# A change to a kernel

A Trainium2 kernel in raw Bass. Each change is traced through the code before it is run; then its result is given, and at the end why.

## The inputs

From the reference program:

~~~python
D_MODEL = 1024
BATCH = 1
SEQ = 256
DEPTH = 2
N_MEM = 256
A_HEADS = 4
A_QK_DIM = 64
A_V_DIM = 2 * A_QK_DIM
A_QK_COLS = A_HEADS * 2 * A_QK_DIM
A_WIDTH = A_HEADS * A_V_DIM
POOL_WINDOWS = (2, 4, 8, 16)
POOL_GROUPS = len(POOL_WINDOWS)
POOL_GROUP_DIM = (D_MODEL // 2) // POOL_GROUPS
POOL_WIDTH = POOL_GROUPS * POOL_GROUP_DIM
EVEN_IN = 2 * A_QK_COLS + A_WIDTH + POOL_WIDTH
EVEN_MIX = A_WIDTH + POOL_WIDTH
CONV_WIDTH = 3
CONV_DIM = D_MODEL
X_HEADS = 4
X_HEAD_DIM = D_MODEL // X_HEADS
D_FF = 4 * D_MODEL
REL_BUCKETS = 32
REL_MAX_EXACT = REL_BUCKETS // 2
REL_MAX_DIST = 128
Q_BLOCK = 128
N_EVEN = (DEPTH + 1) // 2
N_ODD = DEPTH // 2
EPS = 1e-6
DEPTH_2 = 1
FOX_HEADS = 8
FOX_HEAD_DIM = 64
FOX_WIDTH = FOX_HEADS * FOX_HEAD_DIM
RET_HEADS = 4
RET_HEAD_DIM = 128
RET_WIDTH = RET_HEADS * RET_HEAD_DIM
MIX_WIDTH = FOX_WIDTH + RET_WIDTH
D_FF_2 = 4 * D_MODEL
RET_CHUNK = 128
ROPE_BASE = 10000.0
N_MOD = 6
IN_COLS = 4 * FOX_WIDTH + FOX_HEADS + 4 * RET_WIDTH
def setup_inputs(seed=0):
    out = dict(first_inputs(seed))
    for name, value in second_inputs(seed + 1).items():
        if name != "x":
            out[name + "_2"] = value
    return out
def setup_inputs(seed=0):
    import zlib
    import numpy as np
    out = dict(_drawn_inputs(seed))
    spreads = {}
    factors = {'mem_norm_g': 8.0,
     'norm_xattn_g': 8.0,
     'final_norm_g': 2.728,
     'lambda_q1': 8.0,
     'subln_g': 4.621,
     'q_norm_gain_2': 8.0,
     'k_norm_gain_2': 8.0,
     'fox_out_gain_2': 30.102,
     'ret_out_gain_2': 27.244}
    for name, (base, spread) in spreads.items():
        noise = np.random.default_rng([zlib.crc32(name.encode()), seed]).standard_normal(out[name].shape)
        drawn = base * np.exp(spread * noise) if base else spread * noise
        out[name] = __import__('jax').numpy.asarray(drawn.astype(out[name].dtype))
    for name, factor in factors.items():
        out[name] = (out[name] * factor).astype(out[name].dtype)
    return out
~~~

## The kernel

This version passes the check below. Parts that the changes do not touch are left out, as marked.

~~~python
from contextlib import ExitStack
import math
import numpy as np
import concourse.bass as bass
from concourse import mybir
F32 = mybir.dt.float32
F32R = mybir.dt.float32r
BF16 = mybir.dt.bfloat16
ALU = mybir.AluOpType
ACT = mybir.ActivationFunctionType
AX_X = mybir.AxisListType.X
P = 128
D = 1024
S = 256
T = S // P
KC = D // P
NB = 512
HC = KC // 2
# ... lines 19 to 35 left out
SECTIONS = [
    ("l0_u", _blocks("ab_in", [3])),
    ("l0_q", _blocks("ab_in", [0])),
    ("l0_k", _blocks("ab_in", [1])),
# ... lines 40 to 42 left out
    ("kv1a", _blocks("wkv1", [0])),
    ("q0", _blocks("wq0", [0, 1])),
    ("o0", _blocks("wo0", [0, 1])),
    ("kv1b", _blocks("wkv1", [1])),
    ("mlp0", _mlp("w1_0", "w2_0")),
    ("kv1c", _blocks("wkv1", [2])),
    ("conv", _blocks("conv_in", [2, 4, 0, 3, 5, 1])),
# ... lines 50 to 65 left out
UNIT = {}
UNITS = []
NAME = []
for _name, _list in SECTIONS:
    UNIT[_name] = len(UNITS)
# ... lines 71 to 73 left out
NH = 2 * NU
# ... lines 75 to 88 left out
NORMS = ["mix0", "mem", "x0", "mlp0", "mix1", "x1", "mlp1", "mix2", "mlp2"]
STATS = NORMS[:7] + ["final"] + NORMS[7:]
GAINS = ["mix0", "mem", "x0", "mlp0", "mix1", "x1", "mlp1", "final"]
# ... lines 92 to 97 left out
    def at(self, label):
        return self.sem, self.value[label]
    def up(self, label):
        assert self.order[self.raised] == label, (self.order[self.raised], label)
        self.raised += 1
        return self.sem, 1
# ... lines 104 to 133 left out
for _name, _n in (("subln", 1), ("pool_scale", 4), ("conv", 24), ("qg", 1), ("kg", 1), ("foxg", 4),
# ... lines 135 to 142 left out
def program(nc, ctx, d, out):
# ... lines 144 to 147 left out
    def signal(name, labels):
        return Signal(sem(name), labels)
# ... lines 150 to 156 left out
    with nc.sbuf_tensor("mt", [P, KC, 2, S], F32R) as mt:
        mt_hi, mt_lo = mt[:, :, 0, :], mt[:, :, 1, :]
    late = sb("late", [P, 4096])
    key_scale = late[:, 0:S]
# ... lines 161 to 191 left out
    def cut(ap, a):
        return ap.rearrange("p (a b) -> p a b", a=a)
# ... lines 194 to 197 left out
    q_t, k_t, v_nat = w(0, 4, S), w(1024, 4, S), w(2048, T, NB)
# ... lines 199 to 236 left out
    gated = w(5120, 2 * T, NB)
    mod_dram = nc.dram_tensor("mod_rows", (48, P), F32, kind="Internal").ap()
    def mod_row(n):
        return bass.AP(tensor=mod_dram.tensor, offset=n * D, ap=[[0, P], [1, D]])
    row_dram = nc.dram_tensor("bias_row_store", (4, 384), F32, kind="Internal").ap()
    rows_dram = nc.dram_tensor("bias_rows", (4, P, 384), F32, kind="Internal").ap()
    landed = [sem(f"half_landed{n}") for n in range(RING)]
    chunk_landed = [sem(f"first_chunks_landed{n}") for n in range(HC)]
    hi_ready, lo_ready = sem("hi_ready"), sem("lo_ready")
    half_used = sem("half_used")
    filled = [sem(f"bank_filled{n}") for n in range(8)]
    freed = [sem(f"bank_freed{n}") for n in range(8)]
    ada_landed, ada_used = sem("ada_landed"), sem("ada_used")
    loads = (["x0", "x1", "ident", "mem", "consts", "rel", "lam", "pool", "bias", "c", "ff", "const2", "decay",
              "scale_m", "shift_m", "gate_m", "scale_f", "shift_f", "gate_f"]
             + ["gain_" + g for g in GAINS])
    loaded = {name: sem("loaded_" + name) for name in loads}
    bias_stored, out_stored = sem("bias_stored"), sem("out_stored")
    stat_tiles = [(n, t) for n in STATS for t in range(T)]
    norm_tiles = [(n, t) for n in NORMS for t in range(T)]
    EARLY = [("mix0", t) for t in range(T)] + [("mem", t) for t in range(T)]
    SQ_ORDER = []
    for _n in STATS:
        if _n not in ("final", "mix2"):
            SQ_ORDER += [(_n, t, b) for t in range(T) for b in range(2)]
    ROOT_ORDER = [(n, t) for n, t, b in SQ_ORDER if b == 1]
    squares = signal("squares_summed", SQ_ORDER)
    mean_done = signal("mean_done", [x for x in ROOT_ORDER if x[0] != "mlp2"])
# ... lines 265 to 270 stand in the diff
    pad_set = sem("pad_set")
    vec_step, act_step = sem("vector_step"), sem("scalar_step")
    set_up = sem("constants_set")
    bias_masked = signal("bias_masked", [0, 1])
    pool_y_ready = signal("pool_y_ready", [0, 1])
    YT = [("pool", 0), ("pool", 1), ("conv", 0), ("conv", 1)]
    yt_ready = signal("yt_ready", YT)
    yt_hi_ready = signal("yt_hi_ready", YT[0:2] + [("diff", 0), ("diff", 1)] + [("x0", hd) for hd in range(4)] + YT[2:4]
                         + [("x1", hd) for hd in range(4)]
                         + [("mixed", x, t) for x in ("fo", "ro") for t in range(T)])
    lam_sums, lam_exp, lam_ready = (signal("lambda_sums", [0, 1]), signal("lambda_exp", [0, 1]),
                                    signal("lambda_ready", [0]))
    GROUPS = [(name, g) for name in ("d", "x0", "x1") for g in range(4)]
    shift_ready = signal("shift_ready", GROUPS)
    diff_exp = signal("diff_exp", range(4))
    probs_ready = signal("probs_ready", GROUPS)
    diff_squared, diff_mean = signal("diff_squared", range(2)), signal("diff_mean", range(2))
    diff_eps, diff_root = signal("diff_eps", range(2)), signal("diff_root", range(2))
    subln_ready = signal("subln_ready", [0])
    c_ready = signal("c_ready", [0])
    mod_ready = signal("mod_ready", [0, 1])
    conv_z, conv_y_ready = signal("conv_z", [0, 1]), signal("conv_y", [0, 1])
    ff_hi_ready, ff_ready = signal("ff_hi", [0]), signal("ff_ready", [0])
    b_col_ready, gk_ready = signal("forget_column", [0]), signal("gain_column", [0])
    BY_HALF = [(t, b) for t in range(T) for b in range(2)]
    FINAL_SQ = [("h", 0, 0), ("g", 0, 0), ("h", 0, 1), ("g", 0, 1), ("h", 1, 0), ("g", 1, 0), ("h", 1, 1), ("g", 1, 1)]
    fin_sq = signal("final_squares", FINAL_SQ)
    hg_ready = signal("gained", [(0, 0), (0, 1), (1, 0), (1, 1)])
# ... lines 299 to 319 left out
    decayed = signal("decayed", [(a, k) for a in range(4) for k in range(2)])
    gate_ready = signal("gate_ready", [(x, t) for x in ("fo", "ro") for t in range(T)])
    mixed = signal("mixed", [(x, t) for x in ("fo", "ro") for t in range(T)])
    mlp2_scaled = signal("mlp2_scaled", BY_HALF)
    HIDDEN = [(m, j, c) for m in range(3) for j in range(4) for c in range(2)]
    BY_TILE = [(1, 0, 0), (2, 0, 0)]
    hid_hi = signal("hidden_hi", [x for x in HIDDEN if x not in BY_TILE])
    hid_sq = signal("hidden_square", [y for x in HIDDEN for y in
                                      ([x + (t,) for t in range(T)] if x in BY_TILE else [x])])
    hid_ready = signal("hidden_ready", [x for x in HIDDEN if x not in BY_TILE])
    hid_relu = signal("hidden_relu", [x + (t,) for x in BY_TILE for t in range(T)])
    hid_hi_tile = signal("hidden_hi_tile", [x + (t,) for x in BY_TILE for t in range(T)])
    gated_done = signal("gated_done", [(x, t, n) for x in ("out2", "mlp2") for t in range(T) for n in range(2)])
    fills = {}
    claims = [0] * 8
    fill_count = [0] * 8
    def fill(label):
        return fills[label][1]
    def read(label):
        n, _, k = fills[label]
        return freed[n], k
    def free(label):
        return freed[fills[label][0]], 1
    def bank(label):
        return ps[:, fills[label][0], :]
    def turn_bank(t, j):
        return 4 + 2 * (T - 1 - t) + j
    MERGED = []
# ... lines 348 to 354 stand in the diff
    low_kept = signal("low_kept", [(u, n) for u in MERGED for n in range(2)])
    ADA_AT = [(0, 1), (0, 2), (1, 0), (1, 1), (1, 2), (2, 1), (2, 2), (3, 1)]
    QUERIES = [UNIT[n] + a for n in ("q0", "q1") for a in range(2)]
    block = ctx.enter_context(nc.Block())
    @block.tensor
    def _(pe):
        XT, YT_, MT = (xt_hi, xt_lo, xt), (yt_hi, yt_lo), (mt_hi, mt_lo, mt)
        def claim(n, label):
            if claims[n]:
                pe.wait_ge(freed[n], claims[n])
            claims[n] += 1
            fills[label] = (n, None, claims[n])
            return ps[:, n, :]
        def filled_by(mm, label):
            n, _, k = fills[label]
            fill_count[n] += 1
            fills[label] = (n, (filled[n], fill_count[n]), k)
            mm.then_inc(filled[n], 1)
        def used(mm, u, b, label=None):
            p = POS[(u, b)]
            mm.then_inc(half_used, 1)
            if label is not None:
                n, _, k = fills[label]
                fills[label] = (n, (half_used, p + 1), k)
        def need(u, b):
            pe.wait_ge(lo_ready, split_count(POS[(u, b)]))
        def wait_all(waits):
            for wait in waits:
                pe.wait_ge(*wait)
        def unit_w(u, x, banks, waits=((), ()), hooks={}):
            for b in range(2):
                slot = POS[(u, b)] % RING
                for j in range(4):
                    if (b, j) in hooks:
                        hooks[b, j]()
                    if j == 0:
                        need(u, b)
                        wait_all(waits[b])
                    if b == 0 and j % 2 == 0:
                        claim(banks[j // 2], ("u", u, j // 2))
                    o = ps[:, banks[j // 2], (j % 2) * S:(j % 2 + 1) * S]
                    for k in range(HC):
                        c = b * HC + k
                        for n, (xs, ws) in enumerate(((x[0], hi), (x[0], lo), (x[1], hi))):
                            mm = pe.matmul(o, ws[:, slot, k, j * P:(j + 1) * P], xs[:, c, :],
                                           start=(c == 0 and n == 0 and j % 2 == 0),
                                           stop=(c == KC - 1 and n == 2), skip_group_check=True)
                    if b == 1 and j == 1:
                        filled_by(mm, ("u", u, 0))
                used(mm, u, b, ("u", u, 1) if b else None)
        def unit_m(u, x, banks, waits=((), ()), hooks={}):
            def upper(b, j):
                if b == 0:
                    claim(banks[j], ("u", u, j))
                for k in range(HC):
                    mm = pe.matmul(ps[:, banks[j], :], hi[:, POS[(u, b)] % RING, k, j * P:(j + 1) * P],
                                   flat(x[2][:, b * HC + k]), start=(b == 0 and k == 0),
                                   stop=(b == 1 and k == HC - 1), skip_group_check=True)
                return mm
            def lower(b, j):
                for k in range(HC):
                    mm = pe.matmul(ps[:, banks[j], 0:S], lo[:, POS[(u, b)] % RING, k, j * P:(j + 1) * P],
                                   x[0][:, b * HC + k, :], start=False, stop=False, skip_group_check=True)
                return mm
            for b, parts in ((0, (upper, lower)), (1, (lower, upper))):
                for part in parts:
                    for j in range(4):
                        if part is parts[0]:
                            if j == 0:
                                need(u, b)
                                wait_all(waits[b])
                        if part is upper and (b, j) in hooks:
                            hooks[b, j]()
                        mm = part(b, j)
                        if b == 1 and part is upper and j < 3:
                            filled_by(mm, ("u", u, j))
                used(mm, u, b, ("u", u, 3) if b else None)
        def tile_half(u, b, x, t, n, first, last, hooks={}, key=None, lower=None):
            slot = POS[(u, b)] % RING
            for k in range(HC):
                if key + (k,) in hooks:
                    hooks[key + (k,)]()
# ... lines 437 to 444 left out
        def unit_x(u, x, banks, norm=None, hooks={}):
            for t in range(T):
                for b in range(2):
                    if (t, b) in hooks:
                        hooks[t, b]()
# ... lines 450 to 453 left out
                    if b == 0:
                        claim(banks[t], ("u", u, t))
                    mm = tile_half(u, b, x, t, banks[t], b == 0, b == 1, hooks, (t, b),
# ... lines 457 to 461 left out
        def pair(u, waits=((), ()), hooks={}, first=True, last=True):
            for n in range(2):
                need(u + n, 0)
                wait_all(waits[0])
                for t in range(T):
                    if (0, n, t) in hooks:
                        hooks[0, n, t]()
                    if first:
                        claim(2 * t + n, ("pair", u, n, t))
                    mm = tile_half(u + n, 0, YT_, t, 2 * t + n, first, False, hooks, (0, n, t))
                used(mm, u + n, 0)
            for t in range(T):
                for n in range(2):
# ... lines 475 to 477 left out
                    if (1, n, t) in hooks:
                        hooks[1, n, t]()
                    mm = tile_half(u + n, 1, YT_, t, 2 * t + n, False, last, hooks, (1, n, t))
# ... lines 481 to 486 left out
        def transposes(n, t):
            pe.wait_ge(*normed.at((n, t)))
            for j in range(2):
                o = claim(turn_bank(t, j), (n, t, j))
# ... lines 491 to 494 left out
        def transposes_by_half(n, t):
            for j in range(2):
                pe.wait_ge(*rows_ready.at((n, t, j)))
                o = claim(turn_bank(t, j), (n, t, j))
# ... lines 499 to 510 left out
        def turn_probs(grp, e, heads, tiles, part=0, n=6):
            o = claim(n, ("t", grp, part))
# ... lines 513 to 515 left out
        def mod_turn(n, b):
            def run():
                pe.wait_ge(*mod_ready.at(n))
                o = claim(b, ("mod", n))
                filled_by(pe.transpose(o[0:24, 0:P], mod[:, 24 * n:24 * n + 24], ident[:, :]), ("mod", n))
            return run
        def bias_rows():
            pe.wait_ge(loaded["rel"], 32)
            o = claim(3, "bias_row")
            filled_by(pe.matmul(o[0:4, 0:384], rel[0:BUCKETS, :], bucket_m[0:BUCKETS, :], start=True, stop=True),
                      "bias_row")
        def first_rows(t):
            pe.wait_ge(loaded[f"x{t}"], 16)
            for n in range(HC):
                o = claim(4 + n, ("mix0", n)) if t == 0 else ps[:, 4 + n, :]
# ... lines 531 to 533 left out
                                      ident[:, :])
                if t == T - 1:
                    filled_by(mm, ("mix0", n))
        def first_unit(u):
            def product(xs, ws, b, k, c, t, start, stop):
                return pe.matmul(ps[:, t, :], xs[:, c, t * P:(t + 1) * P], ws[:, POS[(u, b)], k, :], start=start,
                                 stop=stop, skip_group_check=True)
            for c in range(KC):
                b, k = c // HC, c % HC
                if c == 0:
                    pe.wait_ge(*x_hi.at(0))
                    pe.wait_ge(hi_ready, 1)
                    for t in range(T):
                        claim(t, ("u", u, t))
                        product(xt_hi, hi, b, k, c, t, True, False)
                pe.wait_ge(lo_ready, c + 1)
                if c % 2 == 0:
                    pe.wait_ge(*read(("mix0", c // 2)))
                for t in range(T):
                    if c > 0:
                        product(xt_hi, hi, b, k, c, t, False, False)
                    product(xt_hi, lo, b, k, c, t, False, False)
                    mm = product(xt_lo, hi, b, k, c, t, False, c == KC - 1)
                    if c == KC - 1 and t == 0:
                        filled_by(mm, ("u", u, 0))
                if k == HC - 1:
                    used(mm, u, b, ("u", u, 1) if b else None)
        def zero_products(n):
# ... lines 562 to 568 stand in the diff
                mm = pe.matmul(o[:, t * P:(t + 1) * P], rstd[:, c:c + 1].to_broadcast((P, P)), ident[:, :],
                               start=True, stop=True, skip_group_check=True)
            filled_by(mm, "key_scale")
        pe.wait_ge(zeroed, 1)
        zero_products(9)
        pe.wait_ge(loaded["ident"], 16)
        first_rows(0)
        pe.wait_ge(loaded["gain_mix0"], 16)
        o = claim(3, "gain_col")
        filled_by(pe.transpose(o[:, 0:KC], gain_rows, ident[0:KC, 0:KC]), "gain_col")
        first_rows(1)
        zero_products(3)
# ... lines 581 to 587 stand in the diff
            n = g // 2
            if g % 2 == 0:
                claim(4 + n, ("pool_t", n))
            for t, ts in ((0, slice(0, P + POOL_REACH)), (1, slice(P, S))):
                mm = pe.matmul(ps[:, 4 + n, (g % 2) * S + ts.start:(g % 2) * S + ts.stop],
                               u_nat[:, t, g * P:(g + 1) * P], pool_m[:, t, g, ts], start=(t == 0), stop=(t == T - 1),
                               skip_group_check=True)
            if g % 2 == 1:
                filled_by(mm, ("pool_t", n))
        def pooled():
            for g in range(4):
                n = g // 2
                if g % 2 == 0:
                    pe.wait_ge(*read(("pool_t", n)))
                    claim(6 + n, ("pool_y", n))
                mm = pe.matmul(ps[:, 6 + n, (g % 2) * S:(g % 2 + 1) * S], pool_w[:, g, :], pool_t[:, g, :],
                               start=True, stop=True, skip_group_check=True)
                if g % 2 == 1:
                    filled_by(mm, ("pool_y", n))
        unit_x(UNIT["l0_v"], XT, (2, 3),
# ... lines 608 to 613 stand in the diff
                nk = P * (qt + 1)
                for s in range(2):
                    o = claim(4 + s, ("s", ("d", g), s))
                    r = slice(64 * s, 64 * s + 64)
                    for a in range(2):
                        mm = pe.matmul(o[:, a * S:a * S + nk], q_t[r, 2 * hg + a, qt * P:(qt + 1) * P],
                                       k_t[r, 2 * hg + a, 0:nk], start=True, stop=True, skip_group_check=True)
                    filled_by(mm, ("s", ("d", g), s))
            return run
        def diff_turn(g):
            def run():
                pe.wait_ge(*probs_ready.at(("d", g)))
                turn_probs(("d", g), cut(hn[:, g % 2, 0:2 * S], 2), range(2), range(g % 2 + 1))
            return run
        def diff_values(g):
            def run():
                hg, qt = g // 2, g % 2
                if g == 0:
                    evicted(UNIT["l0_v"])
                pe.wait_ge(*read(("t", ("d", g), 0)))
                if qt == 0:
                    claim(7, ("o", ("d", hg)))
                for a in range(2):
                    for kt in range(qt + 1):
                        mm = pe.matmul(ps[:, 7, qt * S + a * P:qt * S + (a + 1) * P],
                                       a_t[:, g % 2, a * (qt + 1) + kt, :],
                                       v_nat[:, kt, (2 * hg + a) * P:(2 * hg + a + 1) * P],
# ... lines 641 to 644 left out
        def diff_rows_turned(hg):
            def run():
                pe.wait_ge(*read(("o", ("d", hg))))
                o = claim(4 + hg, ("do", hg))
# ... lines 649 to 656 left out
        unit_w(kv0, MT, (0, 1), split("mem"), {(0, 2): diff_scores(1), (1, 1): diff_turn(0)})
        unit_w(kv0 + 1, MT, (2, 3), hooks={(0, 0): diff_scores(2), (0, 1): diff_values(0), (0, 2): diff_turn(1),
                                           (1, 0): diff_scores(3), (1, 1): diff_values(1), (1, 3): diff_turn(2)})
        unit_x(kv0 + 2, MT, (0, 1), hooks={(0, 1): diff_values(2), (0, 1, 2): diff_turn(3), (1, 0, 1): diff_values(3),
                                           (1, 1): diff_rows_turned(0)})
        unit_x(kv0 + 3, MT, (2, 3), hooks={(0, 1): diff_rows_turned(1)})
        pair(UNIT["l0_out"], ((yt_ready.at(("pool", 1)),), (read(("do", 0)), read(("do", 1)))))
        def cross(x):
# ... lines 665 to 667 left out
            def scores(hd):
                for n in range(2):
                    pe.wait_ge(*read(("u", u + hd // 2, 2 * (hd % 2) + n)))
                o = claim(4 + hd % 2, ("s", (x, hd)))
# ... lines 672 to 677 left out
            def turns(hd):
                pe.wait_ge(*probs_ready.at((x, hd)))
                e = cut(hn[:, hd // 2, (hd % 2) * NB:(hd % 2 + 1) * NB], 2)
                o = claim(6 + hd % 2, ("t", (x, hd)))
# ... lines 682 to 686 left out
            def values(hd):
                pe.wait_ge(*read(("t", (x, hd))))
                n = 6 + hd % 2 if hd < 2 else 4 + hd % 2
                o = claim(n, ("o", (x, hd)))
# ... lines 691 to 702 left out
            unit_m(u, XT, (6, 7, 4, 5), split(x))
            unit_m(u + 1, XT, (2, 3, 0, 1), hooks={(0, 3): both(scores, 0, 1), (1, 0): both(turns, 0, 1),
                                                   (1, 3): both(values, 0, 1)})
            scores(2)
            hooks = {(0, 0, 0, 1): lambda: scores(3), (0, 1, 0): both(turns, 2, 3), (0, 1, 1): both(values, 2, 3)}
            waits = ((read(("o", (x, 0))), read(("o", (x, 1)))), None)
            return uo, waits, hooks, x
        def cross_out(x, more={}):
            uo, waits, hooks, _ = cross(x)
# ... lines 712 to 715 left out
            pair(uo, (waits[0], ()), {**hooks, (1, 0, 0): late_heads, **more})
        def mlp(m, n, by_tile=False, late={}):
            u0 = UNIT[f"mlp{m}"]
            def hidden_turned(t):
                pe.wait_ge(*hid_sq.at((m, 0, 0, t)))
                o = claim(4 + t, ("hid", m, t))
# ... lines 722 to 724 left out
            for j in range(4):
                u = u0 + 4 * j
                w0, w1 = ((hid_ready.at((m, j, c)),) if (m, j, c) not in BY_TILE else None for c in range(2))
                if j == 0 and by_tile:
# ... lines 729 to 731 left out
                    unit_x(u, XT, (0, 1), n, transposes_late)
                    unit_m(u + 1, XT, (2, 3, 6, 7), hooks={(0, 2): lambda: hidden_turned(1)})
                    w0 = (read(("hid", m, 0)), read(("hid", m, 1)))
                elif j == 0:
                    unit_m(u, XT, range(4, 8), split(n))
                    unit_m(u + 1, XT, range(4, 8))
                else:
                    unit_m(u, XT, range(4, 8))
                    unit_m(u + 1, XT, range(4, 8))
                pair(u + 2, (w0, w1), late if j == 3 else {}, first=(j == 0), last=(j == 3))
        pair_late = (1, 1, 1, 2)
        def filler_w(name, n):
            unit_m(UNIT[name], MT, range(4), hooks={(0, 2): turn(n)[0], (0, 3): turn(n)[1]})
        def filler_x(name, n):
            unit_x(UNIT[name], MT, (0, 1), hooks={(0, 1): turn(n)[0], (1, 0): turn(n)[1]})
        filler_w("kv1a", "x0")
        cross_out("x0")
        filler_w("kv1b", "mlp0")
        mlp(0, "mlp0")
        filler_x("kv1c", "mix1")
        for n in range(6):
            unit_m(UNIT["conv"] + n, XT, (2, 3, 0, 1) if n % 2 == 0 else range(4, 8),
                   split("mix1") if n == 0 else ((), ()), {(1, 0): mod_turn(0, 3)} if n == 3 else {})
        pair(UNIT["conv_out"], ((yt_ready.at(("conv", 0)),), (yt_ready.at(("conv", 1)),)))
# ... lines 756 to 758 left out
        unit_x(UNIT["fk"], XT, (0, 1), "mix2", {(1, 0): lambda: transposes_by_half("mix2", 1)})
        pe.wait_ge(*ff_ready.at(0))
        pe.wait_ge(pad_set, 2)
        o = claim(4, "ff")
# ... lines 763 to 767 left out
        def forget_turned():
            pe.wait_ge(*lf_step.at("l"))
            o = claim(5, "lf")
# ... lines 771 to 773 left out
        def forget_sums():
            pe.wait_ge(loaded["const2"], 16)
            pe.wait_ge(*read("lf"))
            o = claim(6, "cum")
            lf0, lf1 = lf_nat[:, 0:8], lf_nat[:, 8:16]
            pe.matmul(o[:, 0:8], tri_m, lf0, start=True, stop=True, skip_group_check=True)
            pe.matmul(o[:, 8:16], tri_m[:, P - 1:P].to_broadcast((P, P)), lf0, start=True, stop=False, skip_group_check=True)
            filled_by(pe.matmul(o[:, 8:16], tri_m, lf1, start=False, stop=True, skip_group_check=True), "cum")
        unit_x(UNIT["fq"], XT, (2, 3), hooks={(1, 0, 1): forget_turned, (1, 1): forget_sums})
        def aug_turned(x, src, t, b):
            def run():
# ... lines 785 to 789 left out
                for i in range(2):
                    o = claim(b + i, ("aug", x, t, i))
# ... lines 792 to 795 left out
        unit_x(UNIT["fv"], XT, (0, 1), hooks={(0, 1): aug_turned("fk", k_aug, 0, 4), (1, 0): aug_turned("fk", k_aug, 1, 6),
                                              (1, 1): aug_turned("fq", q_aug, 0, 4)})
        aug_turned("fq", q_aug, 1, 6)()
        def fox_scores(g, b):
            qt, heads = (0, range(4 * g, 4 * g + 4)) if g < 2 else (1, range(2 * (g - 2), 2 * (g - 2) + 2))
            nk = P * (qt + 1)
            def run():
# ... lines 803 to 806 left out
                o = claim(b, ("fs", g))
# ... lines 808 to 820 left out
        unit_x(UNIT["rq"], XT, (2, 3), hooks={(0, 0): together(fox_scores(0, 4), fox_scores(1, 5)),
                                              (0, 1): together(fox_scores(2, 6), fox_scores(3, 7)),
                                              (1, 1): together(fox_scores(4, 4), fox_scores(5, 5))})
        def fox_turned(n, b):
            def run():
                for g in ((0, 1) if n < 2 else (2 + n - 2,)):
                    pe.wait_ge(*read(("fs", g)))
                o = claim(b, ("et", n))
# ... lines 829 to 837 left out
        def fox_values(qt, b):
            def run():
# ... lines 840 to 843 left out
                o = claim(b, ("no", "fo", qt))
# ... lines 845 to 851 left out
        def nat_turned(label, ready, src, t, b):
            def run():
                pe.wait_ge(*ready)
                o = claim(b, label)
# ... lines 856 to 859 left out
        unit_x(UNIT["rk"], XT, (0, 1), hooks={(0, 0): together(fox_turned(0, 6), fox_turned(1, 7)),
# ... lines 861 to 864 left out
        unit_x(UNIT["rv"], XT, (2, 3), hooks={(0, 0): fox_turned(5, 6), (0, 1): fox_values(1, 7), (1, 0): mod_turn(1, 6),
                                              (1, 1): together(*rq_turned)})
        def ret_scores(a):
            def run():
# ... lines 869 to 871 left out
                o = claim(4 + a, ("rs", a))
# ... lines 873 to 876 left out
        unit_x(UNIT["fog"], XT, (0, 1), hooks={(0, 1): together(*rk_turned), (1, 0): together(ret_scores(0), ret_scores(1)),
                                               (1, 1): together(ret_scores(2), ret_scores(3))})
        def ret_values(qt, b):
            def run():
                for t in range(qt + 1):
                    pe.wait_ge(*read(("u", UNIT["rv"], t)))
                o = claim(b, ("no", "ro", qt))
# ... lines 884 to 893 left out
        unit_x(UNIT["rg"], XT, (2, 3), hooks={(0, 1): together(ret_values(0, 4), ret_values(1, 5)),
# ... lines 895 to 927 left out
    def _(act):
# ... lines 929 to 936 left out
        def hi_chunk(p, k):
            halves[0] = p + 1
            act.wait_ge(chunk_landed[2 * p + k // 2], 16)
            act.activation(hi[:, p, k], raw[:, p, k], ACT.Copy).then_inc(hi_ready, 1)
        def first_hi(n):
            label = ("mix0", n)
            act.wait_ge(*fill(label))
            for k in range(2):
                c = 2 * n + k
                op = act.activation(xt_hi[:, c, :], cut(bank(label), 2)[:, k, :], ACT.Copy, scale=gain_col[:, c:c + 1])
            op.then_inc(*x_hi.up(n))
        def hi_half(p):
# ... lines 949 to 953 left out
            if ORDER[p][0] - UNIT["out2"] in (0, 1):
                gains = "retg" if ORDER[p][1] else "foxg"
                for k in range(HC):
                    ins = act.activation(hi[:, p % RING, k], raw[:, p % RING, k], ACT.Copy, scale=col(gains, k))
                ins.then_inc(hi_ready, 1)
            elif ORDER[p][0] - UNIT["l0_out"] in (0, 1) and ORDER[p][1] == 1:
                act.wait_ge(*subln_ready.at(0))
                act.activation(hi[:, p % RING], raw[:, p % RING], ACT.Copy, scale=col("subln")).then_inc(hi_ready, 1)
            elif ORDER[p][0] in QUERIES:
                act.activation(hi[:, p % RING], raw[:, p % RING], ACT.Copy, scale=1.0 / 16).then_inc(hi_ready, 1)
            else:
                act.activation(hi[:, p % RING], raw[:, p % RING], ACT.Copy).then_inc(hi_ready, 1)
        def hi_in_pieces(p, name):
# ... lines 967 to 970 left out
            act.activation(hi[:, p % RING, 0:2], raw[:, p % RING, 0:2], ACT.Copy).then_inc(*hi_piece.up(name))
            act.activation(hi[:, p % RING, 2:4], raw[:, p % RING, 2:4], ACT.Copy).then_inc(hi_ready, 1)
# ... lines 973 to 975 left out
        def copy0(u, dst, mid=None, scale=None):
# ... lines 977 to 982 left out
            (act.activation(dst, src, ACT.Copy) if scale is None else act.activation(dst, src, ACT.Copy, scale=scale))\
                .then_inc(*free(("u", u, 0)))
            refill(u, 1)
        def low_parts(u, dst, parts=range(2)):
            for n in parts:
# ... lines 988 to 991 left out
                act.activation(dst[:, 2 * n:2 * n + 2, :], ps[:, b0:b0 + 2, S:NB], ACT.Copy)\
                    .then_inc(*low_kept.up((u, n)))
        def keep_low(u, dst):
            refill(u, 0)
            low_parts(u, dst)
            refill(u, 1)
        def stream(u):
            refill(u, 0)
            refill(u, 1)
# ... lines 1001 to 1009 left out
        def turned_hi_part(n, t, j, dst):
            act.wait_ge(*fill((n, t, j)))
            act.activation(dst[:, j * HC:(j + 1) * HC, t * P:(t + 1) * P], cut(bank((n, t, j)), HC),
                           ACT.Copy).then_inc(*turned_hi.up((n, t, j)))
# ... lines 1014 to 1016 left out
        def keep_turned(grp, dst, part=0):
# ... lines 1018 to 1020 left out
            act.activation(dst, cut(bank(label), 4)[:, 0:n, :], ACT.Copy).then_inc(*free(label))
        def mod_kept(n):
            act.wait_ge(*fill(("mod", n)))
            act.activation(mod_t[n], bank(("mod", n))[0:24, 0:P], ACT.Copy).then_inc(*free(("mod", n)))
        def split_hi(label, dst, src, *wait):
            act.wait_ge(*wait)
            act.activation(dst, src, ACT.Copy).then_inc(*yt_hi_ready.up(label))
        act.dma_start(ident[:, :], d["ident"]).then_inc(loaded["ident"], 16)
        act.dma_start(gain_rows, d["gains"][0].rearrange("(c p) -> c p", c=KC)).then_inc(loaded["gain_mix0"], 16)
        act.wait_ge(*fill("gain_col"))
        act.activation(gain_col[:, :], bank("gain_col")[:, 0:KC], ACT.Copy).then_inc(*free("gain_col"))
        act.wait_ge(*read("gain_col"))
        first_hi(0)
        for c in range(KC):
            hi_chunk(c // HC, c % HC)
            if c % 2 and c + 1 < KC:
                first_hi((c + 1) // 2)
        hi_half(2)
        act.wait_ge(*fill("bias_row"))
        act.activation(bias_row[0:4, :], bank("bias_row")[0:4, 0:384], ACT.Copy).then_inc(*free("bias_row"))
        hi_half(3)
        act.dma_start(gain, d["gains"][1:2, :].to_broadcast((P, D))).then_inc(loaded["gain_mem"], 16)
        for t in range(T):
            act.wait_ge(loaded[f"x{t}"], 16)
            for b in range(2):
                sum_squares("mix0", t, b, h[:, t, :])
        act.wait_ge(loaded["ident"], 16)
        for pad in (ff_hi, ff_lo):
            act.activation(pad[:, 64:], ident[:, 0:120], ACT.Copy).then_inc(pad_set, 1)
        act.wait_ge(*lam_sums.at(1))
        for n in range(2):
            act.activation(lam[:, 2 + n:3 + n], lam[:, n:n + 1], ACT.Exp).then_inc(*lam_exp.up(n))
        first_rstd = stat_tiles.index(("mix0", 0))
# ... lines 1054 to 1072 stand in the diff
        act.wait_ge(*fill(("u", UNIT["l0_v"], 0)))
        act.activation(v_nat[:, 0, :], bank(("u", UNIT["l0_v"], 0)), ACT.Copy,
                       scale=rstd[:, first_rstd:first_rstd + 1]).then_inc(*free(("u", UNIT["l0_v"], 0)))
        for b in range(2):
            label = ("pool_y", b)
            act.wait_ge(*fill(label))
            for a in range(2):
                g = 2 * b + a
                ins = act.activation(pool_y[:, g, :], cut(bank(label), 2)[:, a, :], ACT.Copy,
                                     scale=col("pool_scale", g))
            ins.then_inc(*free(label))
            split_hi(("pool", b), yt_hi[:, 2 * b:2 * b + 2, :], pool_y[:, 2 * b:2 * b + 2, :],
                     *read(label))
        def diff_exps(g):
            nk = P * (g % 2 + 1)
            e = hn[:, g % 2, :].rearrange("p (s a k) -> p s a k", s=2, a=2)
            act.wait_ge(*shift_ready.at(("d", g)))
            for s in range(2):
                for a in range(2):
                    n = 4 * g + 2 * s + a
                    ins = act.activation(e[:, s, a, 0:nk], e[:, s, a, 0:nk], ACT.Exp, bias=shift[:, n:n + 1],
                                         accum_out=total[:, n:n + 1])
            ins.then_inc(*diff_exp.up(g))
        def diff_keep(g):
            keep_turned(("d", g), a_t[:, g % 2, 0:2 * (g % 2 + 1), :])
        def diff_squares(hg):
            label = ("o", ("d", hg))
            act.wait_ge(*fill(label))
            act.activation(diff_sq[:, hg, :], bank(label), ACT.Square, scale=P ** -0.5).then_inc(*diff_squared.up(hg))
# ... lines 1102 to 1117 left out
        act.activation(kv_k[:, 4:6, :], cut(bank(("u", kv0 + 1, 0)), 2), ACT.Copy).then_inc(*free(("u", kv0 + 1, 0)))
# ... lines 1119 to 1127 left out
        def boundary(n, u, filler, dst):
# ... lines 1129 to 1136 left out
            if filler in MERGED:
                keep_low(filler, dst)
            else:
                copy0(filler, dst)
        def boundary_by_tile(n, u, m):
# ... lines 1142 to 1154 left out
            for t in range(T):
# ... lines 1156 to 1162 left out
                act.activation(yt_hi[:, 0:4, t * P:(t + 1) * P], cut(bank(("hid", m, t)), 4), ACT.Copy)\
                    .then_inc(*hid_hi_tile.up((m, 0, 0, t)))
            refill(v, 1)
        def cross(x):
# ... lines 1167 to 1175 left out
            def keep(hd):
                act.wait_ge(*fill(("t", (x, hd))))
                act.activation(p_t[:, hd % 2], cut(bank(("t", (x, hd))), 4), ACT.Copy).then_inc(*free(("t", (x, hd))))
            def out_hi(hd):
                split_hi((x, hd), yt_hi[:, 2 * hd:2 * hd + 2, :], cut(bank(("o", (x, hd))), 2), *fill(("o", (x, hd))))
            keep_low(u, cq_t[:, 0:4, :])
# ... lines 1182 to 1199 left out
        def mlp(m, done=0):
            for j in range(4):
                u = UNIT[f"mlp{m}"] + 4 * j
                for c in range(2):
                    if (m, j, c) in BY_TILE:
                        continue
                    keep_low(u + c, cut(hn[:, c, :], 4))
                    act.wait_ge(*hid_sq.at((m, j, c)))
                    act.activation(yt_hi[:, 4 * c:4 * c + 4, :], cut(hn[:, c, :], 4), ACT.Copy)\
# ... lines 1209 to 1213 left out
        boundary("x0", UNIT["l0_out"], UNIT["kv1a"], kx)
# ... lines 1215 to 1222 left out
        keep_low(UNIT["kv1b"], kv_k[:, 4:8, :])
        mlp(0)
        boundary("mix1", UNIT["mlp0"] + 14, UNIT["kv1c"], kv_v[:, 0, 0:NB])
        for b in range(2):
            u = UNIT["conv"] + 3 * b
# ... lines 1228 to 1236 left out
            keep_low(u + 1, z_pad[:, :, 2:])
            act.wait_ge(*conv_z.at(b))
            keep_low(u + 2, gate_c)
            split_hi(("conv", b), yt_hi[:, 4 * b:4 * b + 4, :], conv_y, *conv_y_ready.at(b))
# ... lines 1241 to 1244 left out
        act.activation(ff_hi[:, 0:64], ff_raw, ACT.Copy).then_inc(*ff_hi_ready.up(0))
# ... lines 1246 to 1267 left out
        for t in range(T):
            act.wait_ge(*fin_r.at(("1", t)))
            act.activation(h[:, t, :], hgn[:, t, :], ACT.Copy, scale=rstd[:, 14 + t:15 + t]).then_inc(*h_scaled.up(t))
# ... lines 1271 to 1291 left out
        act.activation(lf_nat, bank("lf")[:, 0:16], ACT.Copy).then_inc(*free("lf"))
        head_squares("fq", 1, ("u", UNIT["fq"], 1), 64)
        refill(UNIT["fq"], 0)
        def aug_kept(t):
            act.wait_ge(*gk_ready.at(0))
            for i in range(2):
                label = ("aug", "fk", t, i)
                act.wait_ge(*fill(label))
                act.activation(fk_t[0:65, 4 * i:4 * i + 4, t * P:(t + 1) * P], cut(bank(label)[0:65], 4), ACT.Copy,
# ... lines 1301 to 1304 left out
        def tile_copy(u, t, dst):
            label = ("u", UNIT[u], t)
            act.wait_ge(*fill(label))
            act.activation(dst, bank(label), ACT.Copy).then_inc(*free(label))
# ... lines 1309 to 1319 left out
        def fox_kept(n):
# ... lines 1321 to 1323 left out
            act.activation(dst, cut(bank(label), 4), ACT.Copy).then_inc(*free(label))
# ... lines 1325 to 1345 left out
        def rope_kept(x, t, dst):
            label = ("rt", x, t)
            act.wait_ge(*fill(label))
            act.activation(dst[:, :, t * P:(t + 1) * P], cut(bank(label), 4), ACT.Copy).then_inc(*free(label))
# ... lines 1350 to 1382 left out
    def _(dve):
        steps = [0]
        halves = [0]
        def step(ins, wait=True):
# ... lines 1387 to 1394 left out
        def first_lo(n):
            label = ("mix0", n)
# ... lines 1397 to 1453 left out
        def sums(u, dst, parts=range(4)):
            for n in parts:
                label = ("u", u, n)
                dve.wait_ge(*low_kept.at((u, n // 2)))
                dve.tensor_tensor(dst[:, n, :], bank(label)[:, 0:S], dst[:, n, :], ALU.add).then_inc(*free(label))
        def keep_sums(u, dst):
            refill(u, 0)
            sums(u, dst)
# ... lines 1462 to 1476 left out
        def scaled_row(n, t, src):
            c = stat_tiles.index((n, t))
            dve.wait_ge(*rstd_done.at((n, t)))
            if n == "mix0" or n == "mem" or n in GAINS:
# ... lines 1481 to 1501 left out
            lo_chunk(c // HC, c % HC)
            if c % 2 and c + 1 < KC:
                first_lo((c + 1) // 2)
        for k in range(2, RING):
            lo_half(k)
        dve.wait_ge(loaded["consts"], 16)
        dve.wait_ge(loaded["lam"], 16)
        for n in range(2):
            dve.tensor_tensor_reduce(lam_in[:, 2 * n, :], lam_in[:, 2 * n, :], lam_in[:, 2 * n + 1, :], 1.0, 0.0,
                                     ALU.mult, ALU.add, lam[:, n:n + 1]).then_inc(*lam_sums.up(n))
        dve.tensor_scalar(col("subln"), col("subln"), 1.0 - LAMBDA_INIT, None, ALU.mult).then_inc(*subln_ready.up(0))
        dve.wait_ge(*subln_ready.at(0))
        step(dve.scalar_tensor_tensor(gk[:, :], col("qg"), 64.0 ** -0.5, col("kg"), ALU.mult, ALU.mult))
        dve.memset(gk[64:65, :], 1.0).then_inc(*gk_ready.up(0))
        b_forget = cols[:, COL["b_forget"]]
        dve.wait_ge(loaded["ident"], 16)
        dve.tensor_tensor_reduce(head_inv[:, 0:8], ident[:, 0:8], b_forget, 1.0, 0.0,
                                 ALU.mult, ALU.add, b_col[:, :]).then_inc(*b_col_ready.up(0))
        dve.wait_ge(*lam_exp.at(1))
        dve.scalar_tensor_tensor(lam[:, 4:5], lam[:, 3:4], -LAMBDA_INIT, lam[:, 2:3], ALU.add, ALU.subtract)\
            .then_inc(*lam_ready.up(0))
        first_rstd = stat_tiles.index(("mix0", 0))
        copy1(UNIT["l0_u"], u_nat[:, 1, :], lambda: dve.wait_ge(*rstd_done.at(("mix0", 1))),
              rstd[:, first_rstd + 1:first_rstd + 2])
        keep_sums(UNIT["l0_q"], q_t)
        dve.wait_ge(*rstd_done.at(("mix0", 0)))
        dve.tensor_scalar(q_scale[:, :], rstd[:, first_rstd:first_rstd + T], 64.0 ** -0.5, None, ALU.mult)\
# ... lines 1529 to 1542 stand in the diff
        for b in range(2):
            part = (slice(None), slice(2 * b, 2 * b + 2), slice(None))
            split_lo(("pool", b), part, pool_y[part])
        dve.wait_ge(*bias_masked.at(1))
        dve.wait_ge(*lam_ready.at(0))
        dve.wait_ge(*q_scaled.at(0))
        def diff_logits(g):
            hg, qt = g // 2, g % 2
            nk = P * (qt + 1)
            e = hn[:, g % 2, :].rearrange("p (s a k) -> p s a k", s=2, a=2)
            bias = bias1 if qt else bias0
            for s in range(2):
                label = ("s", ("d", g), s)
                dve.wait_ge(*fill(label))
                if g >= 2 and s == 0:
                    dve.wait_ge(*fill(("t", ("d", g - 2), 0)))
                dve.scalar_tensor_tensor(e[:, s, :, 0:nk], cut(bank(label), 2)[:, :, 0:nk], q_scale[:, qt:qt + 1],
                                         bias[:, 2 * hg:2 * hg + 2, 0:nk], ALU.mult, ALU.add)\
                    .then_inc(*free(label))
            cs = slice(4 * g, 4 * g + 4)
            dve.wait_ge(*read(("s", ("d", g), 1)))
            dve.tensor_reduce(shift[:, cs], cut(hn[:, g % 2, :], 4)[:, :, 0:nk], AX_X, ALU.max, negate=True)\
                .then_inc(*shift_ready.up(("d", g)))
        def diff_probs(g):
            nk = P * (g % 2 + 1)
            e = hn[:, g % 2, :].rearrange("p (s a k) -> p s a k", s=2, a=2)
            dve.wait_ge(*diff_exp.at(g))
            recip_total(4 * g, 4)
# ... lines 1571 to 1589 left out
        def diff_rows(hg):
            label = ("o", ("d", hg))
            dve.wait_ge(*diff_root.at(hg))
            r = diff_r[:, 4 * hg:4 * hg + 4].rearrange("p (a b) -> p a b", b=1).to_broadcast((P, 4, P))
# ... lines 1594 to 1600 left out
        label = ("u", UNIT["l0_v"], 1)
# ... lines 1602 to 1650 left out
        def boundary_mlp2(u):
# ... lines 1652 to 1666 left out
            def rows(t, b):
# ... lines 1668 to 1670 left out
                dve.wait_ge(*rstd_done.at(("mlp2", t)))
# ... lines 1672 to 1726 left out
        def cross(x):
# ... lines 1728 to 1753 left out
            sums(u + 1, cq_t[:, 4:8, :], (0, 1))
            out_lo(0)
            out_lo(1)
            sums(u + 1, cq_t[:, 4:8, :], (2, 3))
# ... lines 1758 to 1773 left out
        def mlp(m):
            for j in range(4):
                u = UNIT[f"mlp{m}"] + 4 * j
                for c in range(2):
# ... lines 1778 to 1781 left out
                    sums(u + c, cut(r, 4))
# ... lines 1783 to 1809 left out
        boundary("x0", UNIT["l0_out"], UNIT["kv1a"], kx)
        cross("x0")
        boundary("mlp0", UNIT["o0"], UNIT["kv1b"], kv_k[:, 4:8, :], early=False)
# ... lines 1813 to 1817 left out
        for b in range(2):
            u = UNIT["conv"] + 3 * b
# ... lines 1820 to 1824 left out
            sums(u + 1, z)
# ... lines 1826 to 1830 left out
            for tap in range(3):
                for c in range(4):
                    wcol = col("conv", 8 * tap + 4 * b + c)
# ... lines 1834 to 1841 left out
            sums(u + 2, gate_c)
# ... lines 1843 to 1846 left out
            split_lo(("conv", b), (slice(None), slice(4 * b, 4 * b + 4), slice(None)), conv_y)
# ... lines 1848 to 1911 left out
        def by_head(x, t, label, dst):
            n, c = HEAD_TILES.index((x, t)), 8 if x != "ro" else 4
            dve.wait_ge(*head_root.at((x, t)))
            r = head_r[:, 8 * n:8 * n + c].rearrange("p (a b) -> p a b", b=1).to_broadcast((P, c, NB // c))
# ... lines 1916 to 1944 left out
        label = ("u", UNIT["fv"], 1)
# ... lines 1946 to 1954 left out
        def rope(x, t, dst):
# ... lines 1956 to 1959 left out
            cos = cos_m[:, t:t + 1, :].to_broadcast((P, 8, 64))
            dve.tensor_tensor(cut(dst, 8), cut(src, 8), cos, ALU.mult).then_inc(*rope_step.up((x, t, 0)))
            sin, nsin = (m[:, t:t + 1, :].to_broadcast((P, 4, 64)) for m in (sin_m, nsin_m))
# ... lines 1963 to 1987 left out
        label = ("u", UNIT["rv"], 1)
# ... lines 1989 to 2041 left out
    def _(gp):
# ... lines 2043 to 2046 left out
        def load_gain(n):
            g = GAINS.index(n)
            gp.dma_start(gain, d["gains"][g:g + 1, :].to_broadcast((P, D))).then_inc(loaded["gain_" + n], 16)
        def root(n, t):
# ... lines 2051 to 2055 left out
            gp.tensor_tensor(rstd[:, c:c + 1], stat[:, 2 * c:2 * c + 1], power[:, :], ALU.pow)\
                .then_inc(*rstd_done.up((n, t)))
# ... lines 2058 to 2065 left out
        gp.dma_start(lam_in, d["lam"].to_broadcast((P, 4, 64))).then_inc(loaded["lam"], 16)
# ... lines 2067 to 2073 left out
        roots("mix0")
# ... lines 2075 to 2091 left out
        gp.dma_start(c_act, d["c"].to_broadcast((P, D))).then_inc(loaded["c"], 16)
        def diff_roots(hg):
# ... lines 2094 to 2097 left out
            gp.tensor_tensor(n, m, power[:, :].to_broadcast((P, 4)), ALU.pow).then_inc(*diff_root.up(hg))
# ... lines 2099 to 2138 left out
        def head_roots(x, t):
# ... lines 2140 to 2156 left out
            gp.tensor_tensor(r, m, power[:, :].to_broadcast((P, c)), ALU.pow).then_inc(*head_root.up((x, t)))
# ... lines 2158 to 2175 left out
        for t in range(T):
            c = stat_tiles.index(("mlp2", t))
            gp.wait_ge(*mlp2_mean.at(t))
            gp.tensor_tensor(rstd[:, c:c + 1], stat[:, 2 * c:2 * c + 1], power[:, :], ALU.pow)\
                .then_inc(*rstd_done.up(("mlp2", t)))
def kernel(**inputs):
# ... lines 2182 to 2194 left out
    stream = _np.stack([weights[n][D * r:D * (r + 1), NB * c:NB * (c + 1)] for n, r, c in UNITS])
    stream = stream.reshape(NH, HC, P, NB).transpose(0, 2, 1, 3)
# ... lines 2197 to 2202 left out
    gains = {"mix0": a["norm_mix_g"][0], "mem": a["mem_norm_g"], "x0": a["norm_xattn_g"][0],
             "mlp0": a["norm_mlp_g"][0], "mix1": a["norm_mix_g"][1], "x1": a["norm_xattn_g"][1],
             "mlp1": a["norm_mlp_g"][1], "final": a["final_norm_g"]}
    arrays = {
        "weights": stream,
# ... lines 2208 to 2227 left out
~~~

## The check

Each version is built for the chip and then run in the instruction-level simulator with its race detector on. The run must end, and the outputs must be finite and agree with the reference within bounds. A version can fail by a data race, a semaphore race, a deadlock, NaN or inf, wrong values, a read of memory that it has not written, or a refusal by the build. The simulator fills memory that was never written with NaN and refuses most reads of bytes that still belong to an earlier tile.

## Change 1, to the kernel above

~~~diff
--- before.py
+++ after.py
@@ -265,6 +265,7 @@
     rstd_done = signal("rstd_done", ROOT_ORDER)
     normed = signal("normed", [x for x in norm_tiles if x[0] not in ("mix0", "mix2", "mlp2")])
     turned_hi = signal("transposed_hi", [(n, t, j) for n, t in norm_tiles if n != "mix0" for j in range(2)])
+    keys_scaled = signal("keys_scaled", range(1))
     x_hi = signal("first_rows_hi", range(HC))
     zeroed = sem("zeroed")
     q_scaled = signal("query_scale", [0])
@@ -348,7 +349,7 @@
     for _u in range(NU):
         name = NAME[_u]
         if (name in ("q0", "q1")
-                or name in ("conv", "l0_q", "kv1a", "kv1b")
+                or name in ("conv", "l0_q", "l0_k", "kv1a", "kv1b")
                 or (name in ("mlp0", "mlp1", "mlp2") and (_u - UNIT[name]) % 4 < 2
                     and (int(name[3]), (_u - UNIT[name]) // 4, (_u - UNIT[name]) % 4) not in BY_TILE)):
             MERGED.append(_u)
@@ -562,7 +563,7 @@
             for _ in range(n):
                 pe.matmul(ps[:, 2, 0:P], late[:, 0:P], late[:, P:2 * P], start=True, stop=True, skip_group_check=True)
         def key_scales():
-            o = claim(6, "key_scale")
+            o = claim(4, "key_scale")
             for t in range(T):
                 pe.wait_ge(*rstd_done.at(("mix0", t)))
                 c = stat_tiles.index(("mix0", t))
@@ -581,7 +582,7 @@
         bias_rows()
         first_unit(UNIT["l0_u"])
         unit_m(UNIT["l0_q"], XT, (4, 5, 2, 3))
-        unit_w(UNIT["l0_k"], XT, (0, 1), hooks={(0, 2): key_scales})
+        unit_m(UNIT["l0_k"], XT, (6, 7, 0, 1), hooks={(1, 0): key_scales})
         pe.wait_ge(loaded["pool"], 32)
         evicted(UNIT["l0_u"])
         for g in range(4):
@@ -608,6 +609,7 @@
                hooks={(0, 1): turn("mem")[0], (1, 0): turn("mem")[1], (1, 1): pooled})
         evicted(UNIT["l0_q"])
         evicted(UNIT["l0_k"])
+        pe.wait_ge(*keys_scaled.at(0))
         def diff_scores(g):
             def run():
                 hg, qt = g // 2, g % 2
@@ -1054,19 +1056,20 @@
         copy0(UNIT["l0_u"], u_nat[:, 0, :], lambda: act.wait_ge(*rstd_done.at(("mix0", 0))),
               rstd[:, first_rstd:first_rstd + 1])
         keep_low(UNIT["l0_q"], q_t)
-        act.wait_ge(*fill("key_scale"))
-        act.activation(key_scale, bank("key_scale")[:, 0:S], ACT.Copy).then_inc(*free("key_scale"))
+        act.wait_ge(*rstd_done.at(("mix0", 1)))
         act.wait_ge(loaded["mem"], 32)
         for t in range(T):
             for b in range(2):
                 sum_squares("mem", t, b, mem_rows[:, t, :])
-        stream(UNIT["l0_k"])
+        act.wait_ge(*fill("key_scale"))
+        act.activation(key_scale, bank("key_scale")[:, 0:S], ACT.Copy).then_inc(*free("key_scale"))
+        keep_low(UNIT["l0_k"], k_t)
         act.wait_ge(bias_stored, 16)
         for b in range(2):
             act.wait_ge(*fill(("pool_t", b)))
             act.activation(pool_t[:, 2 * b:2 * b + 2, :], cut(bank(("pool_t", b)), 2), ACT.Copy)\
                 .then_inc(*free(("pool_t", b)))
-        for n in range(2):
+        for n in range(4):
             act.wait_ge(*read(("u", UNIT["l0_k"], n)))
         turned_hi_parts("mem", 0, mt_hi)
         turned_hi_parts("mem", 1, mt_hi)
@@ -1529,14 +1532,13 @@
             .then_inc(*q_scaled.up(0))
         for t in range(T):
             scaled_row("mem", t, mem_rows)
+        sums(UNIT["l0_k"], k_t)
+        dve.wait_ge(*read("key_scale"))
+        for n in range(4):
+            dve.wait_ge(*read(("u", UNIT["l0_k"], n)))
+        dve.tensor_tensor(k_t, k_t, key_scale.rearrange("p (a b) -> p a b", a=1).to_broadcast((P, 4, S)), ALU.mult)\
+            .then_inc(*keys_scaled.up(0))
         refill(UNIT["l0_k"], 0)
-        dve.wait_ge(*read("key_scale"))
-        for n in range(2):
-            label = ("u", UNIT["l0_k"], n)
-            dve.wait_ge(*fill(label))
-            dve.tensor_tensor(k_t[:, 2 * n:2 * n + 2, :], cut(bank(label), 2),
-                              key_scale.rearrange("p (a b) -> p a b", a=1).to_broadcast((P, 2, S)), ALU.mult)\
-                .then_inc(*free(label))
         refill(UNIT["l0_k"], 1)
         turned_lo_parts("mem", 0, mt_lo, mt_hi)
         turned_lo_parts("mem", 1, mt_lo, mt_hi)
~~~

### Trace

1. Hunks in order.
 - Signals: `keys_scaled`, one label, value 1.
 - `MERGED` gains `l0_k`, so `low_kept` gains two labels.
 - `key_scales` claims bank 4 instead of 6.
 - PE: `l0_k` goes from `unit_w` on banks (0, 1) to `unit_m` on (6, 7, 0, 1), and the key-scale hook moves from (0, 2) to (1, 0).
 - PE: a wait on `keys_scaled` before the diff scores.
 - ACT: `rstd_done` replaces the early key-scale wait. The memory squares come first, then the key-scale copy, then `keep_low(l0_k, k_t)` instead of `stream`. The wait before `turned_hi_parts("mem", ...)` covers four labels.
 - DVE: `sums(l0_k, k_t)`, a wait on `key_scale`, four waits on its own frees, and one multiply of `k_t` [P, 4, 256] raising `keys_scaled`. Both refills follow.

2. Label order of `low_kept`. Units are numbered by `SECTIONS`: `l0_u`, `l0_q`, `l0_k`, then later ones. ACT calls `keep_low` for `l0_q` and next for `l0_k`, so the assertion in `up` meets its labels in order. `keys_scaled` is raised once and awaited at 1.

3. Does `unit_m` with (6, 7, 0, 1) suit `low_parts`? That routine reads `ps[:, b0:b0 + 2, S:NB]`, two adjacent banks. The pairs are 6,7 and 0,1, both adjacent. Each bank holds 512 fp32 columns, one full bank. `sums` adds columns 0:256 to `dst[:, n, :]`, and `k_t` is `w(1024, 4, S)`, the same shape as `q_t`. Every `k_t` byte is written by ACT before DVE reads it, under `low_kept`. In each sum only the bank operand is in PSUM. The Trainium skill's PSUM page allows a VectorE instruction one tensor input there, so this is legal. The multiply has both inputs in SBUF over all 128 partitions, so they start in the same quadrant.

4. Bank claims. Banks 6 and 7 held `("mix0", 2)` and `("mix0", 3)`, whose frees `first_unit` already awaits. Banks 0 and 1 held `l0_u`, freed by the two row copies, which precede on ACT and DVE. Bank 4 goes mix0 (claim 1), `l0_q` j=0 (2), `key_scale` (3), `pool_t` 0 (4). The hook runs at b=1 in the `upper` part, after all four `lower` parts, and waits for `freed[4]` ≥ 2 from the `l0_q` sums. Those need only completed `l0_q` work. `("pool_t", 0)` then waits for the ACT key-scale copy. `turn_bank(0, j)` gives 6 and 7, freed by the first two `l0_k` sums. The claims chain correctly.

5. Is there a cycle among ACT, DVE and PE? ACT: `l0_q` low halves, `rstd_done`, memory load, memory squares, key-scale fill, then `l0_k` low halves. DVE waits in `scaled_row("mem", t)` for roots that follow those squares, then for `low_kept`. The key-scale hook on PE waits only for the two mix0 roots and `freed[4]`. The calls `hi_half(2)` and `hi_half(3)` after the chunked halves 0 and 1 suggest a ring of four, so the delayed DVE refills of `l0_k` would make halves 8 and 9, needed first by `kv0`. The body of `refill` is left out; nothing printed makes ACT's `l0_k` eviction wait on DVE's later refill. No cycle shows.

6. Memory squares now run before the key-scale copy. The removed fill wait implied both mix0 roots, and `act.wait_ge(*rstd_done.at(("mix0", 1)))` keeps that. The scratch destination of `sum_squares` is left out. The key-scale copy still waits for its fill, which lies behind `zero_products` on the PE queue, so that reading of `late` precedes the write.

7. Where does `key_scale` live? `with nc.sbuf_tensor("mt", [P, KC, 2, S], F32R) as mt:` closes after one line, so its bytes are released. The next statement is `late = sb("late", [P, 4096])`. `mt` has 8·2·256 = 4096 elements of 4 bytes, 16 KiB per partition; `late` is the same size and is allocated straight after the release. The two therefore share bytes: `key_scale = late[:, 0:S]` is elements 0..255, which is `mt[:, 0, 0, :]`, chunk 0 of `mt_hi`. This explains why ACT waited for `l0_k` reads before writing `mt_hi`.

8. What orders the last read of `key_scale` against that write?
 - Before: each DVE multiply read `key_scale` and raised `free(("u", l0_k, n))`. ACT waited on both before `turned_hi_parts("mem", 0, mt_hi)`, so the overwrite followed both reads.
 - Now: `free` is raised by `sums`, which reads a bank and `k_t` but not `key_scale`. The reader is the later `dve.tensor_tensor(k_t, k_t, key_scale...)`, which raises only `keys_scaled`. ACT waits on the four frees. After n=3 those are all met while the multiply may not have started.

9. Does another path close it? The first overwrite is `turned_hi_part("mem", 0, 0, mt_hi)`, writing `mt_hi[:, 0:4, 0:128]`, which includes `key_scale[:, 0:128]`. It waits for `fill(("mem", 0, 0))`.
 - The transposes wait for `normed` of mem, raised on DVE before the sums, and for banks 6 and 7, freed by sums n=0 and n=1. None of these follows the multiply.
 - PE's wait on `keys_scaled` stands after `unit_x(UNIT["l0_v"], ...)`, whose hooks hold those transposes.
 - ACT's `pool_t` fills depend on PE work before `l0_v` and on the key-scale copy.
 - DVE's refills follow the multiply, but on the ring of step 5 they feed halves beyond `l0_v`.
 - `keys_scaled` is awaited nowhere on ACT.

 The write on ACT and the read on DVE are therefore unordered. The architecture page of the Trainium skill says that engines run in parallel and synchronise only through semaphores.

10. Remaining places. The multiply in place follows its own sums through four semaphore waits, so that same-engine dependency is closed. PE reads `k_t` only after `keys_scaled`, so the scores see scaled keys. `turned_lo_parts` on DVE writes `mt_lo`, which is `mt[:, :, 1, :]` and shares no bytes with `key_scale`, so it is no second hazard.

11. Weighing. Bank claims, label orders and the eviction arithmetic hold, and no deadlock shows. The one fault is the write of `mt_hi` chunk 0 by ACT against DVE's reading of `key_scale` in the same bytes, because the free signals moved to instructions that do not read it. Wrong keys would need an unlucky schedule, but the missing order exists on every schedule, so the race detector should report it first. The forecast is a data race in SBUF.

Verdict before the run: it fails with a data race (chance of passing: 6 in 100).

### Result

The version failed with a data race.

~~~text
RaceCondition: Single-core race (core 0)
WRITE(mt) without proper synchronization with prior op READ(late) which is DVE instruction #46, but this WRITE is only synchronized with DVE instructions through #45.
Prior Instruction I-8057 : DVE TensorTensor wait:S[bank_freed1]>=2 out=[dt.float32@work_set+1024:[[11264, 128], [1, 1024]]] in=[dt.float32@work_set+1024:[[11264, 128], [1, 1024]], dt.float32@late_set:[[4096, 128], [0, 4], [1, 256]]] op=AluOpType.mult  update:S[keys_scaled]++1
Current Instruction I-6827 : ACT Activation wait:S[bank_filled6]>=3 out=[dt.float32r@mt_set:[[4096, 128], [512, 4], [1, 128]]] in=[dt.float32@ps_set+3072:[[4096, 128], [1, 512]], 0, 1, 0] func=ActivationFunctionType.Copy  update:S[transposed_hi]++1
~~~

## Trying a fix

Steps 7 to 9 already found this fault. DVE TensorTensor I-8057, instruction #46, reads `late` and raises `keys_scaled`. ACT Activation I-6827 writes `mt`, knowing DVE only through #45. The repair must order ACT's first `mt_hi` write after `keys_scaled`.

~~~diff
--- before.py
+++ after.py
@@ -1072,4 +1072,5 @@
         for n in range(4):
             act.wait_ge(*read(("u", UNIT["l0_k"], n)))
+        act.wait_ge(*keys_scaled.at(0))
         turned_hi_parts("mem", 0, mt_hi)
         turned_hi_parts("mem", 1, mt_hi)
~~~

The awaited count of 1 is raised only by the multiply that reads `key_scale`, so the `mt_hi` write follows that read. ACT has already issued the `l0_k` low halves and the key-scale copy, and DVE needs nothing later from ACT to reach the multiply, so no cycle appears. The one risk left is a second race or semaphore fault behind this one, likely only through omitted routines such as `refill`. Chance of passing: 86 in 100.

The patched version passed the check.

The run confirms that the SBUF race is gone and that neither a cycle nor a hidden fault follows in the simulator; the patched version was not run on a chip. The patch cures the fault. The first `mt_hi` write now waits for the last read of `key_scale`, as it did before the change. The four free waits kept above it are redundant for ordering, since the multiply awaits the same frees.

## Why change 1 failed

The rule is that a write must be ordered after every earlier read of the same bytes, and that a semaphore proves, of the engine that raised it, no instruction after the one that raised it. The first follows from the Trainium skill's architecture page: engines run in parallel, synchronise only through semaphores, and unsynchronised access is a real hazard. The message shows the second: the frees prove DVE only through #45, and the read is #46.

In the original kernel each multiply reading `key_scale` itself raised `free(label)`, so ACT's wait on those frees covered the reads.

On a chip the same order is missing. Whether the overlap occurs there was not run.

The trace in hindsight. Steps 7 and 8 decided the case, and the message bears both out. The recounts hold: 8·2·256 = 4096 words; bank 6 is filled by mix0, `l0_k` and mem, giving `bank_filled6` >= 3; bank 1 is freed by `l0_u` and then `l0_k`, giving `bank_freed1` >= 2. Step 5 inferred a ring of four, on which step 9 leans; the lines that would settle it are left out. The patched version adds only an ACT wait, so the doubts about deadlock, bank claims and label order close in the simulator.

To carry over. When an eviction is split so that the bank's free is raised before the last reader of a side buffer, check each wait on that free which also guarded reuse of the side buffer's bytes, here aliased by `mt`; the reuse must still be ordered after that last reader, for instance by a wait on the reader's own signal or on a later one.
